# A change to a kernel

A Trainium2 kernel in raw Bass. Each change is traced through the code before it is run; then its result is given, and at the end why.

## The inputs

From the reference program:

~~~python
D_MODEL = 1024
BATCH = 1
SEQ = 1024
DEPTH = 1
EXPAND = 2
D_INNER = EXPAND * D_MODEL
D_CONV = D_INNER // 2
D_RET = D_INNER - D_CONV
RET_HEADS = 4
RET_QK_DIM = 256
RET_V_DIM = D_RET // RET_HEADS
CONV_WIDTH = 31
CHUNK = 128
ROPE_BASE = 10000.0
NORM_EPS = 1e-6
N_IN = 3 * D_CONV + 2 * RET_HEADS * RET_QK_DIM + 2 * D_RET
_first_inputs = first_inputs
_narrow_inputs = first_inputs
CHUNK_2 = 64
D_MIX = D_MODEL
HEAD_DIM = 64
GROUP_W = D_MIX // 4
A_GROUPS = GROUP_W // HEAD_DIM
A_BLOCK = 128
B_HEADS = GROUP_W // HEAD_DIM
B_PREV_CHUNKS = 8
B_BAND = (B_PREV_CHUNKS + 1) * CHUNK_2
REL_CLIP = 128
C_HEADS = GROUP_W // HEAD_DIM
IDX_HEADS = 8
IDX_DIM = 64
TOPK_MAX = 256
Q_BLOCK = 128
T5_BUCKETS = 32
T5_MAX_DIST = 128
N_MEM = 256
M_HEADS = GROUP_W // HEAD_DIM
DEEPNORM_ALPHA = (2 * DEPTH) ** 0.25
DEEPNORM_BETA = (8 * DEPTH) ** -0.25
LN_EPS = 1e-5
D_IN = sum(SPLITS)
_first_inputs_2 = second_inputs
_narrow_inputs_2 = second_inputs
CHUNK_3 = 64
D_FF = 2816
def setup_inputs(seed=0):
    out = dict(first_inputs(seed))
    for name, value in second_inputs(seed + 1).items():
        if name != "x":
            out[name + "_2"] = value
    for name, value in third_inputs(seed + 2).items():
        if name != "x":
            out[name + "_3"] = value
    return out
def setup_inputs(seed=0):
    import zlib
    import numpy as np
    out = dict(_drawn_inputs(seed))
    spreads = {}
    factors = {}
    for name, (base, spread) in spreads.items():
        noise = np.random.default_rng([zlib.crc32(name.encode()), seed]).standard_normal(out[name].shape)
        drawn = base * np.exp(spread * noise) if base else spread * noise
        out[name] = __import__('jax').numpy.asarray(drawn.astype(out[name].dtype))
    for name, factor in factors.items():
        out[name] = (out[name] * factor).astype(out[name].dtype)
    return out
~~~

## The kernel

This version passes the check below. Parts that the changes do not touch are left out, as marked.

~~~python
from contextlib import ExitStack
import numpy as np
import concourse.bass as bass
from concourse import mybir
F32 = mybir.dt.float32
F32R = mybir.dt.float32r
I32 = mybir.dt.int32
ACT = mybir.ActivationFunctionType
ALU = mybir.AluOpType
AXX = mybir.AxisListType.X
P = 128
S = 1024
D = 1024
KT = D // P
TT = S // P
# ... lines 16 to 18 left out
HEADS = 4
# ... lines 20 to 38 left out
T2 = {"a_u": (0, 2), "a_g": (2, 2), "bq": (4, 2), "bk": (6, 2), "bg": (8, 2), "cq": (10, 2), "ck": (12, 2),
# ... lines 40 to 44 left out
        self.eng, self.sem, self.n = eng, sem, 0
# ... lines 46 to 54 left out
def bcast(ap, offset, n, reps=P):
    return bass.AP(ap.tensor, offset, [[0, reps], [1, n]])
def build(nc, a, out):
    top = ExitStack()
    held = []
    def sem(name):
        held.append(nc.alloc_semaphore(name))
        return held[-1]
# ... lines 63 to 66 left out
    def at(kb, name, shape, dt=F32):
        size = 4 * int(np.prod(shape[1:]))
        assert kb * 1024 + size <= 206 * 1024, (name, kb, size)
        return nc.alloc_sbuf_tensor_at(name, shape, dt, offset=17 * 1024 + int(kb * 1024))
    with top:
# ... lines 72 to 74 left out
        ones_row = at(3.5, "ones_row", [1, P])
# ... lines 76 to 79 left out
        pair = [top.enter_context(nc.psum_tensor(f"pair{i}", [P, 2, HALF], F32)) for i in range(4)]
# ... lines 81 to 83 left out
        def flat(pr):
            return pr[:, :, :].rearrange("p a b -> p (a b)")
# ... lines 86 to 115 left out
        with nc.Block() as block:
            @block.sync
            def _(sp):
                sp.dma_start(cols[:], a["cols"]).then_inc(consts_in, 16)
                sp.dma_start(ident[:], a["ident"]).then_inc(consts_in, 16)
                sp.dma_start(adab[:], bcast(a["ada_b"], 0, 3 * D)).then_inc(consts_in, 16)
# ... lines 122 to 127 left out
            def _(act):
# ... lines 129 to 141 left out
                for k in range(KT):
# ... lines 143 to 145 left out
                    nc.scalar.activation(u_raw[:, k % 2, :], flat(pair[(3 + k) % 4]), ACT.Identity,
                                         bias=msum[:, k:k + 1], scale=g1[:, k:k + 1]).then_inc(xt_free, 1)
            @block.vector
            def _(dve):
                chain = Count(dve, dve1)
                nc.vector.memset(mean_w[:], 1.0 / D)
                nc.vector.memset(ones_row[:], 1.0)
# ... lines 153 to 166 left out
                nc.vector.tensor_tensor(mod[:, 0:D], flat(pair[0]), adab[:, 0:D], ALU.add)
                nc.vector.tensor_tensor(mod[:, D:2 * D], flat(pair[1]), adab[:, D:2 * D], ALU.add)
                chain.then(nc.vector.tensor_tensor(gate_bc[:], flat(pair[2]), adab[:, 2 * D:3 * D], ALU.add))
                for i in range(16):
                    chain.mark(nc.vector.tensor_tensor_reduce(
                        out=mod[:, i * P:(i + 1) * P], in0=mod[:, i * P:(i + 1) * P],
                        in1=ident[:], scale=1.0, scalar=0.0, op0=ALU.mult, op1=ALU.add,
                        accum_out=msum[:, i:i + 1]))
                chain.settle()
                nc.vector.scalar_tensor_tensor(g1[:], msum[:, 8:16], 1.0, col("norm_g"), ALU.add,
# ... lines 177 to 224 left out
        def split_tiles(pool, parts, n, ready, hi_ok, split, used, base):
            w_hi, w_lo = parts
            with pool.Fori(0, n // 2) as i:
                for s in range(2):
                    pool.wait_ge(ready[s], i * 16 + (base // 2 + 1) * 16)
                    pool.wait_ge(used, i * 2 + (base + s + 1))
                    nc.gpsimd.tensor_tensor(w_hi[:, s, :, :], wt[:, s, :, :],
                                            ones_col[:].rearrange("p (a b) -> p a b", b=1).broadcast_to([P, KT, P]),
# ... lines 233 to 357 left out
        def first_scalar(act):
# ... lines 359 to 373 left out
            for n in range(N_JOBS):
                if n < GLU:
                    act.wait_ge(job_mm, n + 1)
                    if n % 2 == 0:
# ... lines 378 to 380 left out
                        nc.scalar.activation(sig[:], flat(pair_of(n)), ACT.Sigmoid).then_inc(sig_ok, 1)
                elif n < V0:
# ... lines 383 to 388 left out
                    nc.scalar.activation(qk_st[:, 2 * (i % 2) + s, :], flat(pair_of(n)), ACT.Copy,
# ... lines 390 to 397 left out
                else:
# ... lines 399 to 404 left out
                    nc.scalar.activation(qk_st[:, m % 2, :], flat(pair_of(n)), ACT.Silu).then_inc(evac, 1)
# ... lines 406 to 414 left out
                if n == G0 + 9:
                    act.wait_ge(sq_mm, 1)
                    nc.scalar.activation(inv[:], flat(pair[3]), ACT.Sqrt, bias=eps6[:]).then_inc(std_ok, 1)
# ... lines 418 to 422 left out
        def first_vector(dve):
# ... lines 424 to 426 left out
            def whole_taps(count):
                for i, j in taps[at_tap[0]:at_tap[0] + count]:
# ... lines 429 to 433 left out
                    if j == 0:
                        nc.vector.tensor_scalar(conv_acc[:], x, w, cols[:, bcol + i:bcol + i + 1], ALU.mult,
                                                ALU.add).then_inc(conv_step, 1)
                        continue
                    dst = conv_acc[:] if j < CONV_W - 1 else aT[:, i, PAD:]
                    nc.vector.scalar_tensor_tensor(dst, x, w, conv_acc[:], ALU.mult, ALU.add).then_inc(conv_step, 1)
                at_tap[0] = min(at_tap[0] + count, len(taps))
            def channel_sum():
                dve.wait_ge(conv_step, len(taps))
                for k in range(1, KT):
                    if k > 1:
                        dve.wait_ge(csum_ok, k - 1)
                    nc.vector.tensor_tensor(csum[:], cT[:, 0, :] if k == 1 else csum[:], cT[:, k, :],
                                            ALU.add).then_inc(csum_ok, 1)
            def center():
                dve.wait_ge(mu_mm, 1)
                for k in range(KT):
                    nc.vector.tensor_tensor(cT[:, k, :], cT[:, k, :], flat(pair[2]), ALU.subtract).then_inc(cent_ok, 1)
            def square_sum():
                for k in range(1, KT):
# ... lines 454 to 456 left out
                    nc.vector.tensor_tensor(sqsum[:], sq[0] if k == 1 else sqsum[:], sq[k % 3],
                                            ALU.add).then_inc(sqsum_ok, 1)
# ... lines 459 to 465 left out
            def rotate(i):
# ... lines 467 to 479 left out
                nc.vector.tensor_tensor(x2, x2, rot1[:], ALU.add).then_inc(rot_step, 1)
# ... lines 481 to 488 left out
            for n in range(N_JOBS):
                if n + 2 < N_JOBS:
                    low_part(n + 2)
                if n < GLU and n % 2:
# ... lines 493 to 495 left out
                    nc.vector.tensor_tensor(aT[:, i, PAD:], flat(pair_of(n)), sig[:], ALU.mult).then_inc(evac, 1)
# ... lines 497 to 703 left out
        def ret_vector(dve):
# ... lines 705 to 718 left out
            for c in range(TT):
# ... lines 720 to 729 left out
                if c < TT - 1:
                    for h in range(HEADS):
                        dve.wait_ge(st_mm, HEADS * c + h + 1)
                        st = state[:, h, :, :].rearrange("p d n -> p (d n)")
                        nc.vector.scalar_tensor_tensor(st, st, float(gamma[h] ** P), st_bank[(HEADS * c + h) % 3],
                                                       ALU.mult, ALU.add).then_inc(st_ok, 1)
# ... lines 736 to 754 left out
            for j in range(KT):
# ... lines 756 to 759 left out
                nc.vector.tensor_tensor(ycT[:, j, :], flat(pw_pair[j % 2]), cgate[:, j % 2, :],
# ... lines 761 to 769 left out
        def project_out(tag, lhs, w_tile, w_order, w_loads, res_src, xt, tmp, small, g_bc, b_bc, g_src, b_src, dst,
# ... lines 771 to 851 left out
            def evacuate(act, t):
                act.wait_ge(tr_mm, t + 1)
                nc.scalar.activation((hT[0] if parts else hT)[:, :, t * P:(t + 1) * P],
                                     flat(pair[2]).rearrange("p (k s) -> p k s", s=P), ACT.Copy).then_inc(tr_ok, 1)
            def run_scalar(act, ahead=None):
                for i, (to, src) in enumerate(vecs):
                    act.dma_start(to[:], bcast(src, 0, D)).then_inc(vec_in, 16)
# ... lines 859 to 881 left out
            def run_vector(dve):
# ... lines 883 to 892 left out
                def low_part(t):
                    dve.wait_ge(tr_ok, t + 1)
                    nc.vector.tensor_tensor(hT[1][:, :, t * P:(t + 1) * P],
                                            flat(pair[2]).rearrange("p (k s) -> p k s", s=P),
                                            hT[0][:, :, t * P:(t + 1) * P].bitcast(F32),
                                            ALU.subtract).then_inc(lo_ok, 1)
                for t in range(TT):
                    x_ = xt[:, t % ring, :]
                    y_ = flat(pair[t % 2])
                    dve.wait_ge(out_mm, t + 1)
                    dve.wait_ge(res_in[t % ring], 16 * (t // ring + 1))
                    if first_norm:
# ... lines 905 to 907 left out
                        nc.vector.tensor_tensor(x_, x_, tmp[:], ALU.add).then_inc(res_ok, 1)
# ... lines 909 to 911 left out
                    else:
                        nc.vector.scalar_tensor_tensor(x_, x_, alpha, y_, ALU.mult, ALU.add).then_inc(res_ok, 1)
                        dve.wait_ge(res_ok, t + 1)
                        if bias:
                            chain.then(nc.vector.tensor_tensor(x_, x_, bias[0][:], ALU.add))
# ... lines 917 to 924 left out
                    nc.vector.scalar_tensor_tensor(x_, x_, rv, b_bc[:], ALU.mult, ALU.add).then_inc(h_ok, 1)
# ... lines 926 to 944 left out
        ch_hi, ch_lo, ch_mm, ch_out, h2_lo_ok = (sem(x) for x in ("ch_hi", "ch_lo", "ch_mm", "ch_out", "h2_lo_ok"))
# ... lines 946 to 976 left out
        def out_sync(sp):
# ... lines 978 to 992 left out
            for to, src in ((lg_bc, a["ln_in_g"]), (lb_bc, a["ln_in_b"]), (fg_bc, a["final_g"])):
                sp.dma_start(to[:], bcast(src, 0, D)).then_inc(vec_in, 16)
# ... lines 995 to 1012 left out
            sp.dma_start(b_row[:], bcast(a["b_row2"], 0, N_R2)).then_inc(b_in, 16)
# ... lines 1014 to 1065 left out
        def out_scalar(act):
# ... lines 1067 to 1082 left out
            def evacuate(t):
                act.wait_ge(tr_mm, t + 1)
                nc.scalar.activation(h2_parts[0][:, :, t * P:(t + 1) * P], flat(pair[1]).rearrange("p (k s) -> p k s", s=P),
# ... lines 1086 to 1114 left out
        def out_vector(dve):
            def add(j, t):
# ... lines 1117 to 1120 left out
                nc.vector.tensor_tensor(tmp1[:], flat(bank_of[j]), gate_bc[:], ALU.mult).then_inc(gate_ok, 1)
                dve.wait_ge(gate_ok, t + 1)
                nc.vector.tensor_tensor(xo[j][:], xo[j][:], tmp1[:], ALU.add).then_inc(res_ok, 1)
# ... lines 1124 to 1135 left out
            def finish(j, t):
                dve.wait_ge(cent_ok2, t + 1)
                nc.vector.scalar_tensor_tensor(xo[j][:], xo[j][:], rv1[:, j:j + 1], lb_bc[:], ALU.mult,
                                               ALU.add).then_inc(h_ok, 1)
            def low_part(t):
                dve.wait_ge(tr_ok, t + 1)
                nc.vector.tensor_tensor(h2_parts[1][:, :, t * P:(t + 1) * P],
                                        flat(pair[1]).rearrange("p (k s) -> p k s", s=P),
# ... lines 1144 to 1148 left out
            for g, tokens in enumerate(O_GROUPS):
                at0 = NK * (g + 1)
                if g:
                    for j, t in enumerate(O_GROUPS[g - 1]):
                        out_lows(dve, NK * g + 12 + j)
                        low_part(t)
                out_lows(dve, at0 + 1)
                add(0, tokens[0])
                out_lows(dve, at0 + 2)
                for j, t in enumerate(tokens[1:]):
                    add(j + 1, t)
                out_lows(dve, at0 + 3)
                dve.wait_ge(rms_ok, g + 1)
                nc.vector.reciprocal(rr1, sd1).then_inc(rr_ok, 1)
                dve.wait_ge(rr_ok, g + 1)
                if g == 0:
                    dve.wait_ge(vec_in, 48)
                for j, t in enumerate(tokens):
                    normalize(j, t)
                    out_lows(dve, at0 + 4 + j)
                for j, t in enumerate(tokens):
                    center(j, t)
                    if j == 1:
                        out_lows(dve, at0 + 7)
                dve.wait_ge(sd_ok, g + 1)
                nc.vector.reciprocal(rv1, sd2).then_inc(rv_ok, 1)
                dve.wait_ge(rv_ok, g + 1)
                for j, t in enumerate(tokens):
                    finish(j, t)
                    out_lows(dve, at0 + 8 + j)
            for t in O_GROUPS[-1]:
                low_part(t)
        row2 = at(148, "row2", [P, TT, N_R2])
        kmT = at(172.25, "kmT", [P, 2, MEM])
        vm = at(174.25, "vm", [P, 2, MEM])
        b_row = at(16, "b_row", [P, N_R2])
        tie = at(16, "tie", [P, S])
        counted = at(13, "counted", [P, 2, S], mybir.dt.uint8)
        iws = at(205, "iws", [P, TT, 8])
        small3 = at(205.25, "small3", [P, 80])
        top_i = at(15.5, "top_i", [P, 3, 6], I32)
        top_f = at(15.625, "top_f", [P, 2, 6])
        def chan(name, i=0):
            return T2[name][0] + i
        def chan_at(o):
            if chan("iq") <= o < chan("mq"):
                return 84 + 4 * (o - chan("iq"))
            return 100 if o == chan("ik") else 20 + 4 * (o - chan("mq")) if o >= chan("mq") else 84 + 4 * o
        chT = [at(chan_at(o), f"ch{o}", [P, S]) for o in range(25)]
        relu = at(104, "relu", [P, 2, S])
        mem_sb = at(84, "mem_sb", [P, 2, D])
        memT = at(92, "memT", [P, KT, MEM])
        w_km = at(100, "w_km", [P, 2, D])
        w_vm = at(108, "w_vm", [P, KT, MEM])
        NR0 = 384
        def row_buffers(n):
            width = N_R2 - NR0 if n else NR0
            return (at(116 + KT * width / 256, f"row_hi{n}", [P, KT, width], F32R),
                    at(116, f"row_raw{n}", [P, KT, width]), at(116, f"row_lo{n}", [P, KT, width], F32R))
        w_row = [row_buffers(n) for n in range(2)]
        SC_AT = {t: sum((u + 1) * P for u in range(2, t)) for t in range(2, TT)}
        choice = at(184.5, "choice", [P, sum((u + 1) * P for u in range(2, TT))])
        ch_raw = [wt[:, 0, :, :], wt[:, 1, :, :], at(201, "ch_raw", [P, KT, P])[:]]
        ch_part_lo = [at(kb, f"ch_lo{i}", [P, KT, P], F32R) for i, kb in enumerate((5, 9, 201))]
        ch_part_hi = [at(kb, f"ch_hi{i}", [P, KT, P], F32R) for i, kb in enumerate((177, 104, 108, 176.5, 180.5))]
        mem_in, kv_mm, kv_ok, memT_mm, memT_ok = (sem("mem_in"), sem("kv_mm"), sem("kv_ok"), sem("memT_mm"),
                                                  sem("memT_ok"))
        b_in, wr_in, row_hi, row_lo, row_mm, row_ok, bq_ok, iws_ok = (sem(x) for x in (
            "b_in", "wr_in", "row_hi", "row_lo", "row_mm", "row_ok", "bq_ok", "iws_ok"))
        lg_mm, relu_ok, acc_ok = sem("lg_mm"), sem("relu_ok"), sem("acc_ok")
        corner_set, counts_ok, step_ok, cand_ok, thr_ok, tie_step = (sem("top_" + x) for x in (
            "corner", "counts", "step", "cand", "thr", "tie"))
        QB = [chan("bq"), chan("bq", 1), chan("cq"), chan("cq", 1), chan("mq"), chan("mq", 1)] + \
            [chan("iq", i) for i in range(4)]
        logits = [(t, g) for t in range(2, TT) for g in range(8)]
        groups = [("iq", 4, ACT.Identity, 0.125), ("ik", 1, ACT.Identity, 1.0), ("cg", 2, ACT.Silu, 1.0),
                  ("a_u", 2, ACT.Gelu_apprx_tanh, 1.0), ("a_g", 2, ACT.Silu, 1.0), ("bq", 2, ACT.Identity, 0.125),
                  ("bk", 2, ACT.Identity, 1.0), ("bg", 2, ACT.Silu, 1.0), ("cq", 2, ACT.Identity, 0.125),
                  ("ck", 2, ACT.Identity, 1.0), ("mq", 2, ACT.Identity, 0.125), ("mg", 2, ACT.Silu, 1.0)]
        channels = [(chan(name, i), func, scale) for name, count, func, scale in groups for i in range(count)]
        N_TIES, TIES_AHEAD = 6 * (TT - 2), 36
        N_CH, LATE, FILL = len(channels), 21, (5, 6)
        SGU_AT = 19
# ... lines 1232 to 1242 stand in the diff
        def ch_hi_of(n):
            return ch_part_hi[n if n < 3 else 3 if n % 2 == 0 else 4]
        def channel_weights(sp, n):
            if n >= 3:
                sp.wait_ge(ch_mm, n - 2)
            sp.dma_start(ch_raw[n % 3], a["w_ch2"][channels[n][0], :, :].rearrange("p (k c) -> p k c", k=KT))\
                .then_inc(ch_w[n % 3], 16)
        def channel_high(act, n):
            act.wait_ge(ch_w[n % 3], 16 * (n // 3 + 1))
            if n >= 3:
                act.wait_ge(ch_mm, max(1, n - 1))
            nc.scalar.activation(ch_hi_of(n)[:], ch_raw[n % 3], ACT.Copy).then_inc(ch_hi, 1)
        def channel_step(pe, n, i):
            h, k = divmod(i, KT)
            if i == 0:
                pe.wait_ge(ch_lo, n + 1)
                used = [m for m in range(n) if CH_PAIR[m] == CH_PAIR[n]]
                if used:
                    pe.wait_ge(ch_out, used[-1] + 1)
            last = products(pair[CH_PAIR[n]][:, h, :], [ch_hi_of(n)[:, k, :], ch_part_lo[n % 3][:, k, :]],
                            [x[:, k, h * HALF:(h + 1) * HALF] for x in h2_parts], k, KT)
            if i == 2 * KT - 1:
                last.then_inc(ch_mm, 1)
        def channel(pe, n, h):
            for k in range(KT):
                channel_step(pe, n, h * KT + k)
        def mix_sync(sp):
            for n in range(3, 8):
                channel_weights(sp, n)
            sp.wait_ge(row_mm, TT)
            sp.dma_start(w_row[0][1][:], a["w_row2"][:, :, 0:NR0]).then_inc(wr_in, 16)
            channel_weights(sp, 8)
            channel_weights(sp, 9)
            sp.wait_ge(relu_ok, len(logits))
            sp.wait_ge(acc_ok, len(logits))
            sp.dma_start(mem_sb[:], a["mem"].rearrange("(m p) d -> p m d", p=P)).then_inc(mem_in, 16)
            sp.dma_start(w_km[:], a["w_km"].rearrange("o p k -> p o k")).then_inc(mem_in, 16)
            sp.dma_start(w_vm[:], a["w_vm"]).then_inc(mem_in, 16)
            sp.wait_ge(row_mm, 2 * TT)
# ... lines 1282 to 1288 stand in the diff
            for n in range(N_CH):
# ... lines 1290 to 1296 stand in the diff
                                        ALU.mult).then_inc(a_mixed, 1)
        def row_bank(j):
            return pair[3 * (j % 4 // 2)][:, j % 2, :]
        def row_columns(n):
            return (NR0, N_R2) if n else (0, NR0)
        def mix_tensor(pe):
            def row_projection(step, n):
                c0, c1 = row_columns(n)
                pe.wait_ge(row_lo, step + 1)
                for t in range(TT):
                    j = step * TT + t
                    if t >= 4:
                        pe.wait_ge(row_ok, j - 3)
                    bank = row_bank(j)[:, 0:c1 - c0]
                    for k in range(KT):
                        last = products(bank, [x[:, k, t * P:(t + 1) * P] for x in h2_parts],
                                 [w_row[n][i][:, k, :] for i in (0, 2)], k, KT)
                    last.then_inc(row_mm, 1)
            for n in (3, 4):
                for h in range(2):
                    channel(pe, n, h)
            pe.wait_ge(ch_out, 3)
            row_projection(0, 1)
            pe.wait_ge(ch_out, 5)
            pe.wait_ge(row_ok, TT)
            at_fill = 0
            logit_cols = [sum(logits[m][0] - 1 for m in range(0, n + 1, 2)) for n in range(0, len(logits), 2)]
            for n in range(0, len(logits), 2):
                t, g = logits[n]
                if n >= 2:
                    pe.wait_ge(relu_ok, n - 1)
                for c0 in range(0, (t + 1) * P, HALF):
                    w = min(HALF, (t + 1) * P - c0)
                    for r in (0, 64):
                        last = nc.tensor.matmul(pair[(n + r // 64) % 3][:, c0 // HALF, 0:w],
                                                chT[chan("iq", g // 2)][r:r + 64, t * P:(t + 1) * P],
                                                chT[chan("ik")][r:r + 64, c0:c0 + w], start=True, stop=True)
                        if c0 + w == (t + 1) * P:
                            last.then_inc(lg_mm, 1)
                while at_fill < 4 * KT * (logit_cols[n // 2] - 6) // (logit_cols[-1] - 6):
                    channel_step(pe, FILL[at_fill // (2 * KT)], at_fill % (2 * KT))
                    at_fill += 1
            pe.wait_ge(relu_ok, len(logits))
            pe.wait_ge(ch_out, 7)
            row_projection(1, 0)
            pe.wait_ge(mem_in, 48)
            for m in range(2):
                for k in range(KT):
                    last = nc.tensor.transpose(pair[1 + m][:, k // 4, k % 4 * P:(k % 4 + 1) * P],
                                               mem_sb[:, m, k * P:(k + 1) * P], ident[:])
                last.then_inc(memT_mm, 1)
            pe.wait_ge(memT_ok, 2)
            for o in range(2):
                for k in range(KT):
                    last = nc.tensor.matmul(pair[1][:, o, 0:MEM], w_km[:, o, k * P:(k + 1) * P], memT[:, k, :],
                                            start=(k == 0), stop=(k == KT - 1))
                last.then_inc(kv_mm, 1)
            for m in range(2):
                for k in range(KT):
                    last = nc.tensor.matmul(pair[2][:, m, 0:MEM], memT[:, k, m * P:(m + 1) * P], w_vm[:, k, :],
                                            start=(k == 0), stop=(k == KT - 1))
                last.then_inc(kv_mm, 1)
            pe.wait_ge(row_ok, 2 * TT)
            for n in range(7, SGU_AT):
                if n == 9:
                    pe.wait_ge(kv_ok, 4)
                for h in range(2):
                    channel(pe, n, h)
# ... lines 1365 to 1383 stand in the diff
                    pe.wait_ge(a_mul, n - LATE + 1)
                for h in range(2):
                    channel(pe, n, h)
        def mix_scalar(act):
            def row_high(step, n):
                act.wait_ge(wr_in, 16 * (step + 1))
                nc.scalar.activation(w_row[n][0][:], w_row[n][1][:], ACT.Copy).then_inc(row_hi, 1)
            def evacuate(n):
                o, func, scale = channels[n]
                act.wait_ge(ch_mm, n + 1)
                nc.scalar.activation(chT[o][:], flat(pair[CH_PAIR[n]]), func, bias=col("b_in_2", o),
                                     scale=scale).then_inc(ch_out, 1)
            act.wait_ge(h_ok, TT)
            row_high(0, 1)
            act.wait_ge(bq_ok, 1)
            for n in range(5):
                act.wait_ge(ch_mm, n + 1)
                if n == 0:
                    channel_high(act, 3)
                    channel_high(act, 4)
                if n >= 3:
                    channel_high(act, n + 2)
                evacuate(n)
            for n, (t, g) in enumerate(logits):
                act.wait_ge(lg_mm, n + 1)
                if n >= 2:
                    act.wait_ge(acc_ok, n - 1)
                w = (t + 1) * P
                nc.scalar.activation(relu[:, n % 2, 0:w], flat(pair[n % 3])[:, 0:w], ACT.Relu).then_inc(relu_ok, 1)
                if n == 16:
                    row_high(1, 0)
                if n == 33:
                    act.wait_ge(ch_mm, 6)
                    channel_high(act, 7)
                    evacuate(5)
            act.wait_ge(ch_mm, 7)
            channel_high(act, 8)
            evacuate(6)
            for m in range(2):
                act.wait_ge(memT_mm, m + 1)
                nc.scalar.activation(memT[:, :, m * P:(m + 1) * P],
                                     flat(pair[1 + m]).rearrange("p (k s) -> p k s", s=P), ACT.Copy).then_inc(memT_ok, 1)
            for i in range(4):
                act.wait_ge(kv_mm, i + 1)
                nc.scalar.activation((kmT if i < 2 else vm)[:, i % 2, :], pair[1 + i // 2][:, i % 2, 0:MEM],
                                     ACT.Copy).then_inc(kv_ok, 1)
            act.wait_ge(row_ok, 2 * TT)
            nc.scalar.activation(row2[:, :, 0:MEM], row2[:, :, 0:MEM], ACT.Gelu_apprx_tanh).then_inc(a_gelu, 1)
            for n in range(7, N_CH):
                act.wait_ge(ch_mm, n + 1)
                if n + 2 < N_CH:
                    channel_high(act, n + 2)
                if n < LATE:
                    evacuate(n)
                if n == 12:
                    act.wait_ge(a_mv, 1)
                    nc.scalar.activation(sda, mva[:, :, 1], ACT.Sqrt, bias=eps5[:]).then_inc(a_sd, 1)
            for n in range(LATE, N_CH):
                evacuate(n)
        def mix_vector(dve):
            chain = Count(dve, a_own)
            ROWS_AT = [2, 4, 5, 6, 7, 9, 10, 11]
            def row_low(step, n):
                dve.wait_ge(row_hi, step + 1)
                nc.vector.tensor_tensor(w_row[n][2][:], w_row[n][1][:], w_row[n][0][:].bitcast(F32),
                                        ALU.subtract).then_inc(row_lo, 1)
            def row_evacuation(step, t):
                c0, c1 = row_columns(1 - step)
                j = step * TT + t
                dve.wait_ge(row_mm, j + 1)
                nc.vector.tensor_tensor(row2[:, t, c0:c1], row_bank(j)[:, 0:c1 - c0], b_row[:, c0:c1],
                                        ALU.add).then_inc(row_ok, 1)
            def gate_statistics():
                dve.wait_ge(a_gelu, 1)
                for t in range(TT):
                    chain.mark(nc.vector.bn_stats(st6a[:, t, :], row2[:, t, 0:MEM]))
                chain.settle()
# ... lines 1461 to 1467 stand in the diff
                    chain.mark(nc.vector.scalar_tensor_tensor(row2[:, t, 0:MEM], row2[:, t, 0:MEM], mva[:, t, 0:1],
                                                              a_g_bc[:], ALU.subtract, ALU.mult))
            def gate_norm():
                dve.wait_ge(a_sd, 1)
                chain.mark(nc.vector.reciprocal(rva, sda))
                chain.settle()
                for t in range(TT):
                    nc.vector.scalar_tensor_tensor(row2[:, t, 0:MEM], row2[:, t, 0:MEM], rva[:, t:t + 1], a_b_bc[:],
# ... lines 1476 to 1484 stand in the diff
                w, at0 = (t + 1) * P, 6 * n + t - 2
                if at0 >= 2:
                    dve.wait_ge(counts_ok, at0 - 1)
                nc.vector.tensor_scalar(counted[:, t % 2, 0:w], scores(t), least, None, op, ALU.add,
                                        accum_out=found[:, t - 2:t - 1]).then_inc(counts_ok, 1)
            for n, o in enumerate(QB):
                last = nc.vector.tensor_scalar(col("b_in_2", o), col("b_in_2", o), 0.125, None, ALU.mult)
            last.then_inc(bq_ok, 1)
            row_low(0, 1)
            dve.wait_ge(b_in, 16)
            dve.wait_ge(h2_out[0], 48)
            dve.wait_ge(h2_out[1], 48)
            for t in range(TT):
                row_evacuation(0, t)
            dve.wait_ge(row_ok, TT)
            nc.vector.tensor_scalar(iws[:], row2[:, :, R2["iw"][0]:N_R2], float(8 ** -0.5), None,
                                    ALU.mult).then_inc(iws_ok, 1)
            dve.wait_ge(iws_ok, 1)
            for n, (t, g) in enumerate(logits):
                w = (t + 1) * P
                sc = scores(t)
                dve.wait_ge(relu_ok, n + 1)
                if g == 0:
                    nc.vector.tensor_scalar(sc, relu[:, n % 2, 0:w], iws[:, t, g:g + 1], None,
                                            ALU.mult).then_inc(acc_ok, 1)
                else:
                    dve.wait_ge(acc_ok, n)
                    nc.vector.scalar_tensor_tensor(sc, relu[:, n % 2, 0:w], iws[:, t, g:g + 1], sc, ALU.mult,
                                                   ALU.add).then_inc(acc_ok, 1)
                if n == 18:
                    row_low(1, 0)
            dve.wait_ge(acc_ok, len(logits))
            for t in range(2, TT):
                last = nc.vector.memset(choice[0:64, SC_AT[t] + t * P + 64:SC_AT[t] + (t + 1) * P], 0.98 * LOWEST)
            last.then_inc(corner_set, 1)
            dve.wait_ge(corner_set, 1)
            found, room = top_f[:, 0, :], top_f[:, 1, :]
            thr, cand, step = top_i[:, 0, :], top_i[:, 1, :], top_i[:, 2, :]
            for t in range(2, TT):
                count(0, t, 0.0, ALU.is_ge)
            dve.wait_ge(counts_ok, 6)
            nc.vector.tensor_scalar(thr, found, TOPK - 0.5, 1.0, ALU.is_ge, ALU.subtract).then_inc(thr_ok, 1)
            dve.wait_ge(thr_ok, 1)
            nc.vector.tensor_scalar(cand, thr, 1 << 30, None, ALU.bitwise_xor).then_inc(cand_ok, 1)
            for n in range(31):
                bit = 30 - n
                dve.wait_ge(cand_ok, n + 1)
                for t in range(2, TT):
                    count(n + 1, t, cand[:, t - 2:t - 1].bitcast(F32), ALU.is_ge)
                    if t in (4, TT - 1) and 2 * n + (t > 4) in ROWS_AT:
                        row_evacuation(1, ROWS_AT.index(2 * n + (t > 4)))
                dve.wait_ge(counts_ok, 6 * (n + 2))
                nc.vector.tensor_scalar(step, found, TOPK - 0.5, float(1 << bit), ALU.is_ge, ALU.mult).then_inc(step_ok, 1)
                dve.wait_ge(step_ok, n + 1)
                dve.wait_ge(thr_ok, n + 1)
                if bit:
                    nc.vector.scalar_tensor_tensor(cand, thr, 1 << (bit - 1), step, ALU.bitwise_xor,
                                                   ALU.bitwise_xor).then_inc(cand_ok, 1)
                nc.vector.tensor_tensor(thr, thr, step, ALU.bitwise_xor).then_inc(thr_ok, 1)
                if n == 8:
                    gate_statistics()
                if n == 22:
                    gate_norm()
                if n in (29, 30):
                    gate_product(n - 29)
            dve.wait_ge(thr_ok, 32)
            for t in range(2, TT):
                count(32, t, thr[:, t - 2:t - 1].bitcast(F32), ALU.is_gt)
            dve.wait_ge(counts_ok, 6 * 33)
            nc.vector.tensor_scalar(room, found, -1.0, float(TOPK), ALU.mult, ALU.add).then_inc(tie_step, 1)
            for n in range(TIES_AHEAD):
                tie_operation(dve, n)
        def tie_operation(dve, n):
            t, i = 2 + n // 6, n % 6
            sc, x = choice[:, SC_AT[t]:SC_AT[t] + (t + 1) * P], tie[:, 0:(t + 1) * P]
            least, room = top_i[:, 0, t - 2:t - 1].bitcast(F32), top_f[:, 1, t - 2:t - 1]
            dve.wait_ge(tie_step, n + 1)
            if i == 0:
                nc.vector.tensor_scalar(x, sc, least, None, ALU.is_equal).then_inc(tie_step, 1)
            elif i == 1:
                nc.vector.tensor_tensor_scan(out=x, data0=ones_col[:].broadcast_to([P, (t + 1) * P]), data1=x, initial=0.0,
                                             op0=ALU.mult, op1=ALU.add).then_inc(tie_step, 1)
# ... lines 1567 to 1581 left out
        def chan_keys(name):
            return lambda h: chT[chan(name, h // 2)][64 * (h % 2):64 * (h % 2) + 64, :]
        def row_values(name):
            at0 = R2[name][0]
            return lambda kt, h: row2[:, kt, at0 + h * 64:at0 + (h + 1) * 64]
        s_x, pt_x = at(36, "s_x", [P, 4, BAND]), at(5, "pt_x", [P, 4, BAND])
        s_c, pt_c = at(100, "s_c", [P, 4, S]), at(20, "pt_c", [P, 4, S])
        group_m = {"q": chan("mq"), "gate": chan("mg"), "out": 6, "span": lambda t: (0, 2), "bias": None, "mask": None,
                   "keys": lambda h: kmT[64 * (h % 2):64 * (h % 2) + 64, h // 2, :],
                   "v": lambda kt, h: vm[:, kt, h * 64:(h + 1) * 64], "s": s_x, "pt": pt_x}
        group_b = {"q": chan("bq"), "gate": chan("bg"), "out": 2, "span": lambda t: (max(0, t - 4), min(t + 1, 5)),
                   "bias": lambda h, t, w: bias_b[h // 2][:, h % 2, BAND - w:BAND], "mask": lambda t: None,
                   "keys": chan_keys("bk"), "v": row_values("bv"), "s": s_x, "pt": pt_x}
        group_c = {"q": chan("cq"), "gate": chan("cg"), "out": 4, "span": lambda t: (0, t + 1),
                   "bias": lambda h, t, w: t5[:, h, S - w:S],
                   "mask": lambda t: choice[:, SC_AT[t]:SC_AT[t] + (t + 1) * P] if t >= 2 else None,
                   "keys": chan_keys("ck"), "v": row_values("cv"), "s": s_c, "pt": pt_c}
# ... lines 1599 to 1631 left out
        def score_view(n, hh):
            b = score_banks(n)
            return flat(pair[hh])[:, b[0] * HALF:b[0] * HALF + width(n)]
        def attend_sync(sp):
# ... lines 1636 to 1638 left out
            sp.wait_ge(a_mixed, 2)
# ... lines 1640 to 1643 left out
        def attend_tensor(pe):
            def scores(n):
# ... lines 1646 to 1653 left out
                for c0 in range(0, width(n), HALF):
                    w = min(HALF, width(n) - c0)
                    for hh in range(2):
                        r = 64 * hh
                        last = nc.tensor.matmul(pair[hh][:, score_banks(n)[c0 // HALF], 0:w],
                                                chT[g["q"] + p][r:r + 64, t * P:(t + 1) * P],
# ... lines 1660 to 1688 left out
            pe.wait_ge(ch_out, N_CH - 2)
            for n in range(N_ITEMS + 2):
                if n < N_ITEMS:
                    scores(n)
                if n == 0:
                    pe.wait_ge(ch_out, N_CH)
# ... lines 1695 to 1724 left out
        def attend_vector(dve):
            def maxima(n, hh):
# ... lines 1727 to 1734 left out
                else:
# ... lines 1736 to 1738 left out
                    if mask is None:
                        nc.vector.tensor_tensor_reduce(out=s_, in0=p_, in1=bias, scale=1.0, scalar=LOWEST,
                                                       op0=ALU.add, op1=ALU.max, accum_out=m_).then_inc(maxed, 1)
                        dve.wait_ge(maxed, biased[n] + hh + 1)
                        dve.sem_inc(drained, 1)
                    else:
                        nc.vector.tensor_tensor(s_, p_, bias, ALU.add).then_inc(drained, 1)
                        dve.wait_ge(drained, biased[n] + hh + 1)
                        dve.wait_ge(tie_step, 1 + 6 * (t - 1))
                        nc.vector.tensor_tensor_reduce(out=s_, in0=s_, in1=mask, scale=1.0, scalar=LOWEST,
                                                       op0=ALU.add, op1=ALU.max, accum_out=m_).then_inc(maxed, 1)
                    dve.wait_ge(maxed, biased[n] + hh + 1)
                    nc.vector.tensor_scalar(nmax[:, i:i + 1], m_, -1.0, None, ALU.mult).then_inc(sc_max, 1)
            def reciprocals(n):
# ... lines 1753 to 1758 left out
                nc.vector.tensor_copy(sums_rep[:, n % 2, :, :], rsum[:, at0:at0 + 2].rearrange(
                    "p (h o) -> p h o", o=1).broadcast_to([P, 2, 64])).then_inc(rs_ok, 1)
            def mix(n):
# ... lines 1762 to 1764 left out
                nc.vector.tensor_tensor(gated_rep[:, n % 2, :], rep_slot(n), chT[g["gate"] + p][:, tok],
# ... lines 1766 to 1913 left out
        with nc.Block() as block:
# ... lines 1915 to 2065 left out
            def _(act):
# ... lines 2067 to 2088 left out
                def rows(n):
# ... lines 2090 to 2092 left out
                    nc.scalar.activation(decay(n), flat(pair[2 + n % 2]), ACT.Copy).then_inc(rows_ok, 1)
# ... lines 2094 to 2099 left out
                for w in range(N_T3):
# ... lines 2101 to 2113 left out
                    nc.scalar.activation(p3[:, P3_ORDER[w], :], flat(p3_pair(w)),
# ... lines 2115 to 2122 left out
                for c in range(TT):
# ... lines 2124 to 2132 left out
                    if c < 4:
                        act.wait_ge(pool_mm, c + 1)
                        nc.scalar.activation(y3T[:, c, :], flat(pair[3]), ACT.Copy,
                                             scale=col("pool_scale", c)).then_inc(pool_ok, 1)
            @block.vector
            def _(dve):
# ... lines 2139 to 2147 left out
                own.then(nc.vector.tensor_tensor(lbs[:, 3, :], lbs[:, 1, :], lbs[:, 2, :], ALU.add))
                own.then(nc.vector.reciprocal(lbs[:, 4, :], lbs[:, 3, :]))
                own.then(nc.vector.tensor_tensor(lbs[:, 5, :], lbs[:, 1, :], lbs[:, 4, :], ALU.mult))
                own.then(nc.vector.tensor_scalar(lbs[:, 6, :], lbs[:, 5, :], -1.0, 1.0, ALU.mult, ALU.add))
                step = Count(dve, win_step)
                dve.wait_ge(c3_in, 48)
                for g, w in enumerate(POOL_WINDOWS):
# ... lines 2155 to 2158 left out
                    while m < w:
                        step.then(nc.vector.tensor_tensor(win[1 - i][:, 16:], win[i][:, 16:],
                                                          win[i][:, 16 - m:16 + S - m], ALU.add))
# ... lines 2162 to 2169 left out
                def forget(h):
                    f = p3[:, FT3 + h, :]
                    dve.wait_ge(p3_out, 6 + 2 * h)
                    nc.vector.tensor_scalar(f, f, lbs[:, 6, h:h + 1], lbs[:, 5, h:h + 1], ALU.mult,
                                            ALU.add).then_inc(forget_ok, 1)
# ... lines 2175 to 2177 left out
                    nc.vector.tensor_scalar(kT3[:, h % 2, :], f, -1.0, 1.0, ALU.mult, ALU.add).then_inc(forget_ok, 1)
                def cumulate(h):
                    f = p3[:, FT3 + h, :]
                    dve.wait_ge(ln_ok, h + 1)
                    for c in range(TT):
                        last = nc.vector.tensor_tensor_scan(out=f[:, c * P:(c + 1) * P],
                                                            data0=ones_col[:].broadcast_to([P, P]),
                                                            data1=f[:, c * P:(c + 1) * P], initial=0.0,
                                                            op0=ALU.mult, op1=ALU.add)
                    last.then_inc(cum_ok, 1)
                    dve.wait_ge(cum_ok, h + 1)
                def difference(n):
# ... lines 2190 to 2198 left out
                    nc.vector.tensor_tensor(e, b, b[:, :, m - 1:m].broadcast_to([P, S // size, size]),
# ... lines 2200 to 2212 left out
                def merge(n):
# ... lines 2214 to 2219 left out
                    if kind == "diag":
                        nc.vector.copy_predicated(score[:, h, :].rearrange("p (c s) -> p c s", s=P),
                                                  masks[:, 0:1, :].broadcast_to([P, TT, P]),
                                                  flat(pair[2 + n % 2]).rearrange("p (c s) -> p c s", s=P))\
# ... lines 2224 to 2228 left out
                    nc.vector.copy_predicated(to, m_.broadcast_to([P, TT, 64 // m, m]),
# ... lines 2230 to 2260 left out
                for c in range(TT):
                    if c < TT - 1:
                        dve.wait_ge(st3_mm, c + 1)
                        dve.wait_ge(o3_mm, c + 1)
                        for h in range(HEADS):
                            nc.vector.scalar_tensor_tensor(state3[:, h, :], state3[:, h, :], elast[:, h, c:c + 1],
                                                           pair[1][:, 0, h * P:(h + 1) * P], ALU.mult,
                                                           ALU.add).then_inc(st3_ok, 1)
# ... lines 2269 to 2299 left out
        with nc.Block() as block:
# ... lines 2301 to 2313 left out
            def _(pool):
                pool.sem_inc(up_split, 2)
                for n in range(4):
# ... lines 2317 to 2320 left out
                    nc.gpsimd.tensor_tensor(w_hi, wt[:, n % 2, :, :], ones_col[:].rearrange(
                        "p (a b) -> p a b", b=1).broadcast_to([P, KT, P]), ALU.mult).then_inc(up_hi, 1)
# ... lines 2323 to 2349 left out
            def _(act):
# ... lines 2351 to 2353 left out
                with act.Fori(0, FT // 2) as i:
                    for j in range(4):
                        act.wait_ge(up_mm, i * 4 + (j + 3))
                        act.wait_ge(g_ok, i * 2 + (j // 2 + 1))
                        nc.scalar.activation(ua[:, j, :], flat(pair[up_pairs[j]]), ACT.Identity,
# ... lines 2359 to 2365 left out
            def _(dve):
# ... lines 2367 to 2371 left out
                with dve.Fori(0, FT // 2) as i:
                    for j in range(4):
                        dve.wait_ge(lin_ok, i * 4 + (j + 1))
                        nc.vector.scalar_tensor_tensor(ua[:, j, 1:], flat(pair[up_pairs[j]])[:, 0:S - 1],
                                                       cols[:, bass.ds(i * 4 + (w0 + 2 * FT + j), 1)], ua[:, j, 1:],
                                                       ALU.mult, ALU.add).then_inc(cv_step, 1)
                        dve.wait_ge(cv_step, i * 4 + (j + 1))
                        nc.vector.scalar_tensor_tensor(ua[:, j, 2:], flat(pair[up_pairs[j]])[:, 0:S - 2],
                                                       cols[:, bass.ds(i * 4 + (w0 + j), 1)], ua[:, j, 2:],
                                                       ALU.mult, ALU.add).then_inc(up_free, 1)
# ... lines 2382 to 2400 left out
        with nc.Block() as block:
# ... lines 2402 to 2421 left out
            def _(act):
                act.dma_start(lg_d[:], bcast(a["ln2_g"], 0, D)).then_inc(dn_vec, 16)
                act.dma_start(lb_d[:], bcast(a["ln2_b"], 0, D)).then_inc(dn_vec, 16)
# ... lines 2425 to 2487 left out
            def _(dve):
                chain = Count(dve, dn_own)
                for g in range(2):
                    tiles = range(g * NG, (g + 1) * NG)
                    dve.wait_ge(xd_in[g], 16 * NG)
                    for t in tiles:
                        dve.wait_ge(dn_mm, t + 1)
                        nc.vector.scalar_tensor_tensor(xd[:, t, :], xd[:, t, :], ALPHA, flat(pair[t % NG]), ALU.mult,
                                                       ALU.add).then_inc(dn_res, 1)
# ... lines 2497 to 2514 left out
                    for t in tiles:
                        nc.vector.scalar_tensor_tensor(xd[:, t, :], xd[:, t, :], rv_d[:, t % NG:t % NG + 1], lb_d[:],
                                                       ALU.mult, ALU.add).then_inc(dn_h, 1)
# ... lines 2518 to 2530 left out
def shape_constants():
# ... lines 2532 to 2547 left out
    return {
        "ident": np.eye(P, dtype=f), "cosT": np.cos(theta).astype(f), "sinT": np.sin(theta).astype(f),
        "ret_mask": mask.astype(f), "qk_dec": np.concatenate([qdec, kdec], 1).astype(f),
        "levels": lev, "pool_inv": np.ascontiguousarray(np.broadcast_to(inv[None], (P, 4, 16))),
    }
def layout(x):
# ... lines 2554 to 2556 left out
    seg = dict(zip("a_u a_v a_g bq bk bv bg cq ck cv cg iq ik iw mq mg".split(), zip(cut[:-1], cut[1:])))
    def pick(m, names):
        return np.concatenate([m[..., seg[n][0]:seg[n][1]] for n in names], axis=-1)
    chan = ["a_u", "a_g", "bq", "bk", "bg", "cq", "ck", "cg", "iq", "mq", "mg", "ik", "ik"]
# ... lines 2561 to 2566 left out
    packed = {
# ... lines 2568 to 2571 left out
        "b_in_2": columns(pick(b2, chan)), "pool_scale": columns(x["pool_scale_3"][0]),
# ... lines 2573 to 2577 left out
    sent = {
# ... lines 2579 to 2584 left out
        "w_ch2": tiled(pick(w2, chan)), "w_row2": rows(pick(w2, row)), "b_row2": pick(b2, row)[None],
        "a_ln_g": x["a_ln_g_2"], "a_ln_b": x["a_ln_b_2"],
        "a_wsT": x["a_ws_2"][0].transpose(2, 0, 1), "a_bs": x["a_bs_2"][0].reshape(1, -1),
# ... lines 2588 to 2608 left out
~~~

## The check

Each version is built for the chip and then run in the instruction-level simulator with its race detector on. The run must end, and the outputs must be finite and agree with the reference within bounds. A version can fail by a data race, a semaphore race, a deadlock, NaN or inf, wrong values, a read of memory that it has not written, or a refusal by the build. The simulator fills memory that was never written with NaN and refuses most reads of bytes that still belong to an earlier tile.

## Change 1, to the kernel above

~~~diff
--- before.py
+++ after.py
@@ -1232,11 +1232,11 @@
         CH_PAIR = [2, 0, 3, 1, 2, 3, 3] + [n % 4 for n in range(7, SGU_AT)] + [2, 3, 0, 1, 2, 3]
         mixedT = at(52, "mixedT", [P, KT, S])
         wsT = at(136, "wsT", [P, HEADS, P])
-        a_row = at(138, "a_row", [1, HEADS * P])
+        a_bias = at(138, "a_bias", [P, 2, P])
         a_g_bc = at(132, "a_g_bc", [P, MEM])
         a_b_bc = at(133, "a_b_bc", [P, MEM])
-        a_in, a_gelu, a_sd, a_mv, a_v_ok, a_mm, a_own, ws_ok, a_mul, a_mixed = (sem(x) for x in (
-            "a_in", "a_gelu", "a_sd", "a_mv", "a_v_ok", "a_mm", "a_own", "ws_ok", "a_mul", "a_mixed"))
+        a_in, a_gelu, a_sd, a_mv, a_v_ok, a_mm, a_own, ws_ok, a_mul, a_ug, a_mixed = (sem(x) for x in (
+            "a_in", "a_gelu", "a_sd", "a_mv", "a_v_ok", "a_mm", "a_own", "ws_ok", "a_mul", "a_ug", "a_mixed"))
         st6a = small3[:, 0:48].rearrange("p (t s) -> p t s", s=6)
         mva = small3[:, 48:64].rearrange("p (t s) -> p t s", s=2)
         sda, rva = small3[:, 64:72], small3[:, 72:80]
@@ -1282,7 +1282,9 @@
             sp.dma_start(a_g_bc[:], bcast(a["a_ln_g"], 0, MEM)).then_inc(a_in, 16)
             sp.dma_start(a_b_bc[:], bcast(a["a_ln_b"], 0, MEM)).then_inc(a_in, 16)
             sp.dma_start(wsT[:], a["a_wsT"]).then_inc(a_in, 16)
-            sp.dma_start(a_row[:], a["a_bs"]).then_inc(a_in, 16)
+            for g in range(HEADS):
+                r = 64 * (g % 2)
+                sp.dma_start(a_bias[r:r + 64, g // 2, :], bcast(a["a_bs"], g * P, P, 64)).then_inc(a_in, 16)
             for n in range(10, N_CH):
                 channel_weights(sp, n)
         def mix_gpsimd(pool):
@@ -1290,7 +1292,13 @@
                 pool.wait_ge(ch_hi, n + 1)
                 nc.gpsimd.tensor_tensor(ch_part_lo[n % 3][:], ch_raw[n % 3], ch_hi_of(n)[:].bitcast(F32),
                                         ALU.subtract).then_inc(ch_lo, 1)
+                if n == 13:
+                    pool.wait_ge(ch_out, 11)
+                    for c in range(2):
+                        g = chT[chan("a_g", c)][:]
+                        nc.gpsimd.tensor_tensor(g, chT[chan("a_u", c)][:], g, ALU.mult).then_inc(a_ug, 1)
             pool.wait_ge(ch_mm, N_CH)
+            pool.wait_ge(a_ug, 2)
             for c in range(2):
                 pool.wait_ge(a_mul, c + 1)
                 nc.gpsimd.tensor_tensor(mixedT[:, c, :], chT[chan("a_u", c)][:], chT[chan("a_g", c)][:],
@@ -1365,19 +1373,13 @@
             pe.wait_ge(ws_ok, 1)
             pe.wait_ge(ch_out, 18)
             for c in range(2):
-                for half in range(2):
-                    for i in range(2):
-                        g = 2 * c + i
-                        nc.tensor.matmul(pair[c][64 * i:64 * i + 64, half, :], ones_row[:, 0:64],
-                                         a_row[:, g * P:(g + 1) * P].rearrange("p (o s) -> p o s", o=1).broadcast_to(
-                                             [1, 4, P]), start=True, stop=False)
                 for t in range(TT):
                     pe.wait_ge(a_v_ok, t + 1)
                     for i in range(2):
                         g = 2 * c + i
                         last = nc.tensor.matmul(pair[c][64 * i:64 * i + 64, t // 4, t % 4 * P:(t % 4 + 1) * P],
-                                                row2[:, t, g * 64:(g + 1) * 64], wsT[:, g, :], start=False,
-                                                stop=(t % 4 == 3))
+                                                row2[:, t, g * 64:(g + 1) * 64], wsT[:, g, :],
+                                                start=(t % 4 == 0), stop=(t % 4 == 3))
                 last.then_inc(a_mm, 1)
             for n in range(SGU_AT, N_CH):
                 if n in (LATE, LATE + 1):
@@ -1461,7 +1463,7 @@
                 for t in range(TT):
                     last = nc.vector.bn_aggr(mva[:, t, :], st6a[:, t, :])
                 last.then_inc(a_mv, 1)
-                dve.wait_ge(a_in, 64)
+                dve.wait_ge(a_in, 16 * (3 + HEADS))
                 nc.vector.memset(wsT[64:128, :, 0:64], 0.0).then_inc(ws_ok, 1)
                 dve.wait_ge(a_mv, 1)
                 for t in range(TT):
@@ -1476,9 +1478,10 @@
                                                    ALU.mult, ALU.add).then_inc(a_v_ok, 1)
             def gate_product(c):
                 dve.wait_ge(a_mm, c + 1)
-                dve.wait_ge(ch_out, 9)
-                u = chT[chan("a_u", c)][:]
-                nc.vector.tensor_tensor(u, flat(pair[c]), u, ALU.mult).then_inc(a_mul, 1)
+                dve.wait_ge(a_ug, 2)
+                nc.vector.tensor_tensor(chT[chan("a_u", c)][:].rearrange("p (t s) -> p t s", s=P),
+                                        flat(pair[c]).rearrange("p (t s) -> p t s", s=P),
+                                        a_bias[:, c:c + 1, :].broadcast_to([P, TT, P]), ALU.add).then_inc(a_mul, 1)
             def scores(t):
                 return choice[:, SC_AT[t]:SC_AT[t] + (t + 1) * P]
             def count(n, t, least, op):
~~~

### Trace

1. Hunks in order.
 - Declarations: `a_row` [1, 512] at 138 becomes `a_bias` [P, 2, P] at 138, and semaphore `a_ug` is added.
 - `mix_sync`: one bias DMA becomes four, each into 64 partitions, on `a_in`.
 - `mix_gpsimd`: at n == 13, two in-place products into the `a_g` tiles, with a wait on `ch_out` 11; later a wait on `a_ug` 2.
 - `mix_tensor`: the K=1 bias matmuls go, and the gate matmuls take `start=(t % 4 == 0)`.
 - `gate_statistics`: the `a_in` wait goes from 64 to `16 * (3 + HEADS)`.
 - `gate_product`: the wait on `ch_out` 9 becomes `a_ug` 2; the operation becomes an add of `pair[c]` and broadcast `a_bias` into the `a_u` tile.

2. Does `a_bias` land on live bytes, now that all partitions are written? It takes 2·128·4 = 1024 bytes, 138 to 139 KiB; `a_row` took 2 KiB. `wsT` is 136 to 138 and `a_b_bc` is 133 to 134, so there is no overlap there. `row_hi0` starts at 116 + 8·384/256 = 128 and ends at 140, so it covers the range. Its last reader is `row_projection(1, 0)`, and the queue has `sp.wait_ge(row_mm, 2 * TT)` above the loads. All 16 row groups are then complete. `row_low(1, 0)` also read `row_hi0`, and PE waited `row_lo` 2 before those matmuls. `row_hi1`, at 128.25 upward, served step 0, which is earlier still. The old occupants are done.

3. Is the end of life of `a_bias` safe? Its last read moves from PE to `gate_product`, which increments `a_mul`; Pool waits `a_mul` and then increments `a_mixed`. `attend_sync` shows `sp.wait_ge(a_mixed, 2)`, but the loads around it are left out, so no placement can be checked there. The printed lines show no later writer of 138 KiB.

4. The four DMAs. For g = 0, 1, 2, 3 the value r is 0, 64, 0, 64 and g // 2 is 0, 0, 1, 1. Source offsets are 0, 128, 256, 384, each read as [[0, 64], [1, 128]], within the 512 elements that `reshape(1, -1)` gives. The destination is [64, 128]. Every partition of both planes is written. Old semantics: for g = 2c + i, partitions 64i to 64i+63 of `pair[c]` received `a_row[g*P + s]` in each 128-column block. Plane c, partitions 64i, holds the same row, so the layout agrees.

5. Is `a_in` counted right? Loads: `a_g_bc`, `a_b_bc`, `wsT`, then four, seven in all, so 7·16 = 112. The wait is 16·(3+4) = 112. A partial sum cannot satisfy it, since every increment is needed; the Trainium skill's DMA page warns that intermediate values say nothing, and none is waited for. The wait stands in `gate_statistics` on DVE (search step 8), and `gate_product` runs on DVE at steps 29 and 30, so the bias is in before its first read.

6. Pool at n == 13. Which channel has `ch_out` 11? Order: iq 0–3, ik 4, cg 5–6, a_u 7–8, a_g 9–10, bq 11–12. Scalar evacuates 0 to 4, 5, 6, then 7 onward, so 11 means channel 10 is evacuated: both `a_u` and both `a_g` are written. Products: `a_g[c] = a_u[c] * a_g[c]`, SBUF F32 operands, no PSUM, legal for Pool. Exact in-place elementwise access has no cross-core dependency, since each core keeps its own partitions.

7. Could Pool's wait close a cycle? Pool reaches n = 13 after `ch_hi` 14. `channel_high(13)` is issued in Scalar's iteration 11, after `evacuate(10)` in iteration 10. That evacuation needs `ch_mm` 11, hence `ch_lo` 11, which Pool gave at n = 10. So the wait depends only on work already released. Scalar's `a_mv` wait falls after `evacuate(12)`, and DVE gives `a_mv` at search step 8 with no need of `a_ug`. PE channel 14 merely starts later. No cycle forms.

8. Ordering around the tiles. DVE's removed wait on `ch_out` 9 guarded the Scalar write of `a_u`. Now `a_ug` 2 follows Pool's `ch_out` 11, so that write precedes DVE's, and Pool's reads of `a_u` are complete too; the count of 2 covers both c, so gate 0 cannot overtake anything. At the end Pool waits `ch_mm` 25, `a_ug` 2 and `a_mul` c+1, then reads both tiles: its own writes are covered by `a_ug` and DVE's by `a_mul`. Value: (spatial + bias) · (u · g), equal to the old product apart from rounding.

9. PSUM without the seed. Can `start=False` blocks add onto stale channel results in `pair[0]` or `pair[1]`? For c = 0, t = 0, i = 0: output partitions 0–63, bank half 0, columns 0–127, start set. The Trainium skill's PSUM page says such a matmul clears the written bits of the whole 2 KiB bank on the quadrants it writes, here 0 and 1. t = 1 writes columns 128–255 without start, finds clear bits and overwrites; t = 3 writes 384–511 likewise. For i = 1 the partitions are 64–127, quadrants 2 and 3, cleared by their own t = 0. At t = 4, t // 4 = 1 and `start` is set again for the second bank; t = 7 ends it. The four column blocks are disjoint and each is written once, so no sum can be lost. Matmuls land in issue order, so the clear precedes t = 1.

10. Did the removed block carry waits? None: `ws_ok` 1 and `ch_out` 18 remain above the loop. Pairs 0 and 1 were last used by channels 16 and 17, both evacuated at `ch_out` 18. `a_v_ok` t+1 still guards row2. Afterwards channels 19 and 20 use pairs 2 and 3; 21 and 22 use pairs 0 and 1 behind `a_mul` 1 and 2, which follow DVE's only read.

11. `gate_product` shapes: output and PSUM view are [128, 8, 128], index t·128 + s, which equals bank t // 4 and column (t % 4)·128 + s; the bias [P, 1, P] is broadcast over 8. There is one PSUM input, and the output is in SBUF, so the operation is legal on VectorE. `gate_product(0)` reads pair 0 after `a_mm` 1 while PE writes pair 1, separate banks.

12. Weighing: no order, count or value broke on the printed lines. The riskiest new access is the unseeded `start=False` matmul at t = 1, closed by `start=(t % 4 == 0)` clearing the whole bank first. The remaining doubt is the hidden attention loads near 138 KiB. The forecast is that the version passes.

Verdict before the run: it passes the check (chance of passing: 84 in 100).

### Result

The version failed with a data race.

~~~text
RaceCondition: Single-core race (core 0)
WRITE(ch13_461) without proper synchronization with prior op READ(a_bias_496) which is DVE instruction #1203, but this WRITE is only synchronized with DVE instructions through #1139.
Prior Instruction I-12639 : DVE TensorTensor wait:S[a_ug]>=2 out=[dt.float32@ch0_448_set:[[1024, 128], [1, 1024]]] in=[dt.float32@pair0_set:[[1024, 128], [1, 1024]], dt.float32@a_bias_496_set:[[256, 128], [0, 8], [1, 128]]] op=AluOpType.add  update:S[a_mul]++1
Current Instruction I-9763 : ACT Activation wait:S[ch_mm]>=21 out=[dt.float32@ch13_461_set:[[1024, 128], [1, 1024]]] in=[dt.float32@pair3_set:[[1024, 128], [1, 1024]], dt.float32@cols_49_set+317:[[518, 128], [1, 1]], 1, 0] func=ActivationFunctionType.Identity  update:S[ch_out]++1
Prior Instruction Traceback:
  File 
~~~

## Trying a fix

The message sets the ACT write of `ch13`, waiting only on `ch_mm` 21, against the earlier DVE read of `a_bias` in `gate_product(0)`, which updates `a_mul`. `chan_at(13)` gives 84 + 4·13 = 136 KiB, so `ch13` (136 to 140) covers `a_bias` at 138 to 139. In `channels`, entry 20 is the second `ck` tile, `ch13`. Its predecessor `a_row` was read by PE before channel 20, so `ch_mm` 21 covered that read. The change moved the bias read to DVE, after `a_mm`, and nothing orders it before ACT's evacuation. The repair must hold `evacuate(20)` until both adds finish, which is `a_mul` 2. Moving the tile would rest on space in left-out lines. `ch12` (132 to 136) covers `a_g_bc` and `a_b_bc`, but PE's `a_v_ok` 8 precedes channel 19, and `wsT` is last read by PE.

~~~diff
--- before.py
+++ after.py
@@ -1436,4 +1436,6 @@
                 if n + 2 < N_CH:
                     channel_high(act, n + 2)
+                if n == LATE - 1:
+                    act.wait_ge(a_mul, 2)
                 if n < LATE:
                     evacuate(n)
~~~

With `a_mul` 2 awaited, ACT writes `ch13` only after both bias reads. The new risk is a cycle. Both adds need `a_mm` 2, which PE gives before channel 19, and `a_ug` 2, which Pool gives at n == 13. DVE's search needs only `a_sd` and earlier row work, all issued before ACT's iteration 20, so no cycle forms. `a_mul` has exactly two increments. A race hidden behind this one, in left-out lines, remains possible but looks unlikely. Chance of passing: 90 in 100.

The patched version passed the check.

The run confirms that the printed race is gone and that the wait closes no cycle; the patched version was not run on a chip. The patch cures the fault. With it, ACT's evacuation of channel 20 and its later work wait for both adds. A PE wait on `a_mul` 2 before channel 20 would also order it. The forecast's "needs only `a_sd` and earlier row work" leaves out `a_in` 112.

## Why change 1 failed

The cause given in the try stands. The rule is the address overlap in the code, together with the Trainium skill's overview: engines run independently and synchronise only through semaphores. Before the change, the order of PE's own queue put the bias read ahead of the matmuls whose result ScalarE waits for.

On a chip ScalarE could overwrite the bias with ck values before VectorE reads it, giving wrong sums (not run).

The trace in hindsight. Step 3 went wrong: "The printed lines show no later writer of 138 KiB." It looked at `attend_sync` and assumed that nothing in the mix phase reuses those bytes, though the lines of `chT` and `chan_at` place a tile there. Step 2 listed only earlier occupants and `a_b_bc` and `wsT`.

Step 10 came close: it followed channels 19 and 20, but checked only their PSUM pairs and never where their evacuation lands. Its "`a_mul` 1 and 2" guard channels 21 and 22, and both waits come after channel 20, whose evacuation overwrites the bias. Asking what had released `a_row` would have shown PE queue order as the only protection, lost once DVE became the reader.

Step 12 then said that "no order, count or value broke on the printed lines", which is false, since the race can be read off the printed lines. It put the remaining doubt on hidden attention loads, which play no part. The counts in steps 5 and 6 hold, 112 on `a_in` and `ch_out` 11 for channel 10, and so does the zero-region argument of step 9.

To carry over. When a change moves the last read of a buffer from one engine to another, list every tile placed by address over those bytes, and for each later writer check that its wait covers the new reader, not just the old one.
